# A change to a kernel

A Trainium2 kernel in Tile for eight cores. Each change is traced through the code before it is run; then its result is given, and at the end why.

## The inputs

From the reference program:

~~~python
D_MODEL = 1024
BATCH = 1
SEQ = 2048
DEPTH = 1
GRID_W = 64
CTX_LEN = 256
D_MIX = D_MODEL
RET_HEADS = 4
RET_DK = 128
RET_DV = 128
RET_W = RET_HEADS * RET_DV
RET_CHUNK = 128
ATT_HEADS = 8
ATT_KV_HEADS = 2
ATT_DH = 64
ATT_W = ATT_HEADS * ATT_DH
ATT_BLOCK = 128
WINDOW = 128
ROPE_BASE = 10000.0
EPS = 1e-6
NEG = -1e30
SPLIT_SIZES = (RET_HEADS * RET_DK, RET_HEADS * RET_DK, RET_W, RET_W,
               ATT_W, ATT_KV_HEADS * ATT_DH, ATT_KV_HEADS * ATT_DH, ATT_W)
IN_COLS = 4 * RET_W + 2 * ATT_W + 2 * ATT_KV_HEADS * ATT_DH
kernel_name = "hymba_retention_swa_sink_prefix_dit"
_drawn_inputs = setup_float32
def setup_float32(seed: int = 0) -> dict:
    key = jax.random.key(0)
    ks = jax.random.split(key, 12)
    f32 = jnp.float32
    x = jax.random.normal(ks[0], (BATCH, SEQ, D_MODEL), f32)
    c = jax.random.normal(ks[1], (BATCH, D_MODEL), f32)
    ctx = jax.random.normal(ks[2], (BATCH, CTX_LEN, D_MODEL), f32)
    c_ctx = jax.random.normal(ks[3], (D_MODEL,), f32)
    w_ada = jax.random.normal(ks[4], (DEPTH, D_MODEL, 3 * D_MODEL), f32) * (0.5 * D_MODEL ** -0.5)
    b_ada = jax.random.normal(ks[5], (DEPTH, 3 * D_MODEL), f32) * 0.02
    w_in = jax.random.normal(ks[6], (DEPTH, D_MODEL, IN_COLS), f32) * (D_MODEL ** -0.5)
    base_logit = jnp.log(2.0 ** (5.0 + jnp.arange(RET_HEADS, dtype=f32)) - 1.0)
    ret_decay_logit = base_logit[None, None, :] + 0.1 * jax.random.normal(ks[7], (DEPTH, 2, RET_HEADS), f32)
    ret_gn_w = 1.0 + 0.02 * jax.random.normal(ks[8], (DEPTH, RET_W), f32)
    att_sink = 0.5 * jax.random.normal(ks[9], (DEPTH, ATT_HEADS), f32)
    w_out = jax.random.normal(ks[10], (DEPTH, D_MIX, D_MODEL), f32) * (D_MIX ** -0.5)
    final_norm_w = 1.0 + 0.02 * jax.random.normal(ks[11], (D_MODEL,), f32)
    return {"x": x, "c": c, "ctx": ctx, "c_ctx": c_ctx, "w_ada": w_ada, "b_ada": b_ada,
            "w_in": w_in, "ret_decay_logit": ret_decay_logit, "ret_gn_w": ret_gn_w,
            "att_sink": att_sink, "w_out": w_out, "final_norm_w": final_norm_w}
def setup_float32(seed=0):
    import zlib
    import numpy as np
    out = dict(_drawn_inputs(seed))
    spreads = {}
    factors = {'ctx': 3.282, 'b_ada': 3.832, 'ret_gn_w': 8.0, 'att_sink': 8.0, 'final_norm_w': 2.826}
    for name, (base, spread) in spreads.items():
        noise = np.random.default_rng([zlib.crc32(name.encode()), seed]).standard_normal(out[name].shape)
        drawn = base * np.exp(spread * noise) if base else spread * noise
        out[name] = __import__('jax').numpy.asarray(drawn.astype(out[name].dtype))
    for name, factor in factors.items():
        out[name] = (out[name] * factor).astype(out[name].dtype)
    return out
def setup_inputs():
    return {k: jnp.asarray(v).astype(jnp.bfloat16) for k, v in setup_float32(0).items()}
~~~

## The kernel

This version passes the check below.

~~~python
import numpy as np
import ml_dtypes
import concourse.bass as bass
from concourse import mybir
F32 = mybir.dt.float32
BF = mybir.dt.bfloat16
AF = mybir.ActivationFunctionType
ALU = mybir.AluOpType
AX8 = ("core_a", "core_b", "hbm")
GROUPS = [list(range(8))]
EPS = 1e-6
NEG = -1e30
CQ, CK, CV, CG, CAQ, CAK, CAV, CAG = 0, 512, 1024, 1536, 2048, 2560, 2688, 2816
def input_shard_spec():
    return {
        "x": (None, AX8, None),
        "w_ada": (None, None, AX8),
        "b_ada": (None, AX8),
    }
def _rope_tables():
    pos = np.arange(2048)
    rows, cols = (pos // 64).astype(np.float64), (pos % 64).astype(np.float64)
    def ang(nf):
        inv = 10000.0 ** (-np.arange(nf) / nf)
        return np.concatenate([rows[:, None] * inv, cols[:, None] * inv], axis=-1)
    ar, aa = ang(32), ang(16)
    s = 64.0 ** -0.5
    parts = [
        np.cos(ar), np.sin(ar), -np.sin(ar),
        np.cos(aa) * s, np.sin(aa) * s, -np.sin(aa) * s,
        np.cos(aa), np.sin(aa), -np.sin(aa),
    ]
    t = np.concatenate(parts, axis=-1)
    t = t.reshape(8, 2, 128, t.shape[-1]).transpose(0, 2, 1, 3)
    return np.ascontiguousarray(t).astype(ml_dtypes.bfloat16)
def _mask_tables():
    m = np.zeros((8, 128, 2, 640), np.float32)
    u = np.zeros((8, 128, 2, 2, 128), np.float32)
    i = np.arange(128)[:, None]
    j = np.arange(128)[None, :]
    for c in range(8):
        for b in range(2):
            blk = 2 * c + b
            m[c, :, b, 256:384] = np.where((j >= i) & (blk > 0), 0.0, NEG)
            m[c, :, b, 512:640] = np.where((j <= i) & (blk < 15), 0.0, NEG)
            u[c, :, b, 0] = np.where((i >= j) & (blk > 0), 3e38, 0.0)
            u[c, :, b, 1] = np.where((i <= j) & (blk < 15), 3e38, 0.0)
    t = np.concatenate([m, u.reshape(8, 128, 2, 256)], axis=-1)
    return t.astype(ml_dtypes.bfloat16)
def _small_tables():
    p = np.arange(128, dtype=np.float32)
    t = np.zeros((8, 128, 18), np.float32)
    for c in range(8):
        for tt in range(2):
            for h in range(4):
                t[c, :, tt * 8 + h] = 255 - (128 * tt + p)
                t[c, :, tt * 8 + 4 + h] = 128 * tt + p
            t[c, :, 16 + tt] = (128 * tt + p) if c >= 4 else 255 - (128 * tt + p)
    return t
def kernel(tc, ins, outs):
    nc = tc.nc
    ET = mybir.EngineType
    from contextlib import ExitStack
    pid = nc.partition_id()
    with ExitStack() as st:
        st.enter_context(tc.manual_schedule(engines={ET.PE, ET.Activation, ET.DVE, ET.SP}))
        _body(tc, nc, pid, ins, outs, st)
def _body(tc, nc, pid, ins, outs, st):
    x, ctx = ins["x"], ins["ctx"]
    w_in = ins["w_in"][0].rearrange("(k p) n -> p k n", p=128)
    w_out = ins["w_out"][0].rearrange("(k p) n -> p k n", p=128)
    out = outs[0]
    rope_d = nc.inline_tensor(_rope_tables(), name="rope_tab")
    mask_d = nc.inline_tensor(_mask_tables(), name="mask_tab")
    small_d = nc.inline_tensor(_small_tables(), name="small_tab")
    ident_d = nc.inline_tensor(np.eye(128).astype(ml_dtypes.bfloat16), name="ident_tab")
    P1 = st.enter_context(tc.tile_pool(name="per", bufs=1))
    WK = st.enter_context(tc.tile_pool(name="work", bufs=2))
    PSM = st.enter_context(tc.tile_pool(name="psm", bufs=2, space=bass.MemoryType.PSUM))
    PSS = st.enter_context(tc.tile_pool(name="pss", bufs=2, space=bass.MemoryType.PSUM))
    PST = st.enter_context(tc.tile_pool(name="pst", bufs=2, space=bass.MemoryType.PSUM))
    def mm_tile(shape, dt=F32):
        return PSM.tile(shape, dt, name="mm", tag="mm")
    def tp_tile(shape, dt=BF):
        return PST.tile(shape, dt, name="tp", tag="tp")
    c2 = P1.tile([16, 128], BF, name="c2")
    wada = P1.tile([128, 8, 384], BF, name="wada", tag="w_ag")
    wada_d = ins["w_ada"][0].rearrange("(k p) n -> p k n", p=128)
    ident = P1.tile([128, 128], BF, name="ident")
    lgt = P1.tile([128, 8], BF, name="lgt")
    bada = P1.tile([2, 384], BF, name="bada")
    xt = P1.tile([128, 2, 1024], BF, name="xt")
    x_d = x[0].rearrange("(t p) d -> p t d", p=128)
    nc.sync.dma_start(out=c2[0:8, :], in_=ins["c"][0].rearrange("(k d) -> k d", d=128))
    nc.scalar.dma_start(out=c2[8:16, :], in_=ins["c_ctx"][:].rearrange("(k d) -> k d", d=128))
    nc.sync.dma_start(out=wada[:, 0:4, :], in_=wada_d[:, 0:4, :])
    nc.scalar.dma_start(out=ident[:], in_=ident_d[:])
    nc.sync.dma_start(out=xt[:, 0, :], in_=x_d[:, 0, :])
    nc.scalar.preload_act_table_set("natural_log_exp_and_others")
    nc.sync.dma_start(out=wada[:, 4:8, :], in_=wada_d[:, 4:8, :])
    nc.sync.dma_start(out=bada[:], in_=ins["b_ada"][0:1, :].broadcast_to([2, 384]))
    nc.sync.dma_start(out=xt[:, 1, :], in_=x_d[:, 1, :])
    nc.sync.dma_start(out=lgt[:], in_=ins["ret_decay_logit"][:].rearrange("a d h -> a (d h)").broadcast_to([128, 8]))
    W = {}
    def load_w(name, c0, n):
        w = P1.tile([128, 8, n], BF, name="w_" + name, tag="w_" + name)
        d = nc.sync.dma_start(out=w[:], in_=w_in[:, :, c0:c0 + n])
        W[name] = w
        return d
    load_w("akv", CAK, 256)
    wz = P1.tile([128, 512], BF, name="wz", tag="kvx")
    nc.vector.memset(wz[:], 0.0)
    lnsc = P1.tile([128, 1], F32, name="lnsc")
    nc.vector.memset(lnsc[:], float(-0.5 * np.log(128.0)))
    mhalf = P1.tile([128, 4], F32, name="mhalf")
    nc.vector.memset(mhalf[:], -0.5)
    eps_t = P1.tile([128, 1], F32, name="eps_t")
    nc.vector.memset(eps_t[:], EPS)
    ones2 = P1.tile([2, 128], BF, name="ones2")
    nc.vector.memset(ones2[:], 0.0)
    nc.vector.memset(ones2[0:1, :], 1.0)
    kTa = P1.tile([128, 2, 4, 128], BF, name="kTa")
    ckTa = P1.tile([128, 2, 256], BF, name="ckTa")
    for kk in (kTa[:].rearrange("p g b f -> p g (b f)"), ckTa[:]):
        nc.gpsimd.memset(kk[0:64, 1, :], 0.0)
        nc.gpsimd.memset(kk[0:1, 1, :], 1.0)
        nc.gpsimd.memset(kk[64:128, 0, :], 0.0)
        nc.gpsimd.memset(kk[64:65, 0, :], 1.0)
    va = P1.tile([128, 6, 2, 65], BF, name="va")
    nc.gpsimd.memset(va[:, :, :, 64:65], 1.0)
    qa = P1.tile([128, 2, 8, 128], BF, name="qa")
    nc.gpsimd.memset(qa[:], 0.0)
    dif = P1.tile([128, 384], F32, name="dif")
    nc.gpsimd.iota(dif[:], pattern=[[1, 384]], base=-128, channel_multiplier=-1, allow_small_or_imprecise_dtypes=True)
    iq = P1.tile([128, 2, 256], F32, name="iq")
    nc.gpsimd.iota(iq[:, 0, :], pattern=[[1, 256]], base=1, channel_multiplier=0, allow_small_or_imprecise_dtypes=True)
    nc.gpsimd.iota(iq[:, 1, :], pattern=[[-1, 256]], base=256, channel_multiplier=0, allow_small_or_imprecise_dtypes=True)
    wps = mm_tile([128, 512])
    for i in range(18):
        nc.tensor.matmul(wps[:], lhsT=wz[:, 0:128], rhs=wz[:], start=True, stop=True)
    cs = P1.tile([16, 128], BF, name="cs")
    ce = WK.tile([16, 128], F32, name="sl_e")
    nc.scalar.activation(ce[:], c2[:], AF.Exp, scale=-1.0)
    cl = WK.tile([16, 128], F32, name="sl_l")
    nc.scalar.activation(cl[:], ce[:], AF.Ln, bias=1.0)
    cg = WK.tile([16, 128], BF, name="sl_s")
    nc.scalar.activation(cg[:], cl[:], AF.Exp, scale=-1.0)
    nc.vector.tensor_mul(cs[:], c2[:], cg[:])
    csT_ps = mm_tile([128, 16], BF)
    nc.tensor.transpose(csT_ps[:], cs[:], ident[0:16, 0:16])
    csT = P1.tile([128, 2, 8], BF, name="csT")
    nc.vector.tensor_copy(csT[:].rearrange("p a k -> p (a k)"), csT_ps[:])
    ada_ps = mm_tile([2, 384])
    for k in range(8):
        nc.tensor.matmul(ada_ps[:], lhsT=csT[:, :, k], rhs=wada[:, k, :], start=(k == 0), stop=(k == 7))
    ada_my = P1.tile([2, 384], BF, name="ada_my")
    gate_ins = nc.vector.tensor_add(ada_my[:], ada_ps[:], bada[:])
    ada_all = P1.tile([2, 8, 384], BF, name="ada_all", tag="kvall")
    with tc.collective(replica_groups=GROUPS, shared_outs=[ada_all[:]], sems=1, stream="ada") as cc:
        (rs,) = cc.sems
        inc = cc.remote_dma_broadcast_einops(ada_all[:], ada_my[:], remote_sem=rs, repeat="R p f -> S p R f")
        cc.wait_inc(rs, inc, acquire=[ada_all[:]])
    adaf = ada_all[:].rearrange("p r f -> p (r f)")
    rope = P1.tile([128, 2, 384], BF, name="rope")
    d0 = nc.sync.dma_start(out=rope[:], in_=rope_d[bass.ds(pid, 1)].rearrange("a p t n -> p (a t) n"))
    tc.add_manual_dep(d0.ins, gate_ins.ins.name,
                      mybir.DependencyInfo(mybir.DependencyClass.Sync, mybir.DependencyReason.DATA), reason="ada first")
    wkv = P1.tile([128, 8, 1024], BF, name="wkv", tag="bigA")
    W["rk"], W["rv"] = wkv[:, :, 0:512], wkv[:, :, 512:1024]
    nc.sync.dma_start(out=W["rk"], in_=w_in[:, :, CK:CK + 512])
    small = P1.tile([128, 18], F32, name="small")
    nc.sync.dma_start(out=small[:], in_=small_d[bass.ds(pid, 1), :, :].rearrange("a p n -> p (a n)"))
    nc.sync.dma_start(out=W["rv"], in_=w_in[:, :, CV:CV + 512])
    ct = P1.tile([128, 2, 1024], BF, name="ct", tag="s_ct")
    ctx_d = ctx[0].rearrange("(t p) d -> p t d", p=128)
    nc.sync.dma_start(out=ct[:], in_=ctx_d)
    wqq = P1.tile([128, 8, 1024], BF, name="wqq", tag="bigB")
    W["aq"], W["rq"] = wqq[:, :, 0:512], wqq[:, :, 512:1024]
    nc.sync.dma_start(out=W["aq"], in_=w_in[:, :, CAQ:CAQ + 512])
    hsel = (pid % 4) * 128
    wc = P1.tile([128, 8, 256], BF, name="wc")
    nc.sync.dma_start(out=wc[:, :, 0:128], in_=w_in[:, :, bass.ds(hsel + CK, 128)])
    nc.sync.dma_start(out=wc[:, :, 128:256], in_=w_in[:, :, bass.ds(hsel + CV, 128)])
    nc.sync.dma_start(out=W["rq"], in_=w_in[:, :, CQ:CQ + 512])
    masks = P1.tile([128, 2, 896], BF, name="masks")
    nc.sync.dma_start(out=masks[:], in_=mask_d[bass.ds(pid, 1)].rearrange("a p t n -> p (a t) n"))
    sink = P1.tile([128, 8], BF, name="sink")
    nc.sync.dma_start(out=sink[:], in_=ins["att_sink"][:].broadcast_to([128, 8]))
    load_w("ag", CAG, 512)
    load_w("rg", CG, 512)
    gnw = P1.tile([128, 4], BF, name="gnw")
    nc.sync.dma_start(out=gnw[:], in_=ins["ret_gn_w"][0].rearrange("(k p) -> p k", p=128))
    wo = P1.tile([128, 8, 1024], BF, name="wo")
    nc.sync.dma_start(out=wo[:], in_=w_out)
    fnw = P1.tile([128, 1024], BF, name="fnw")
    nc.sync.dma_start(out=fnw[:], in_=ins["final_norm_w"][:].unsqueeze(0).broadcast_to([128, 1024]))
    def rstd_of(ms, n):
        r = WK.tile([128, n], F32, name="rs_r%d" % n, bufs=4)
        nc.gpsimd.tensor_scalar(out=r[:], in0=ms, scalar1=EPS, scalar2=None, op0=ALU.add)
        nc.gpsimd.tensor_tensor(out=r[:], in0=r[:], in1=mhalf[:, 0:n], op=ALU.pow)
        return r
    def normed(src, t, dve=False):
        sq = WK.tile([128, 1024], BF, name="sq", tag="xn", bufs=4)
        ss = WK.tile([128, 1], F32, name="ss", bufs=4)
        if dve:
            nc.vector.tensor_tensor_reduce(out=sq[:], in0=src[:, t, :], in1=src[:, t, :], scale=1.0, scalar=0.0,
                                           op0=ALU.mult, op1=ALU.add, accum_out=ss[:])
        else:
            nc.scalar.activation(sq[:], src[:, t, :], AF.Square, accum_out=ss[:])
        l = WK.tile([128, 1], F32, name="rs_l", bufs=4)
        nc.scalar.activation(l[:], ss[:], AF.Ln, bias=eps_t[:], scale=1.0 / 1024)
        r = WK.tile([128, 1], F32, name="rs_e", bufs=4)
        nc.scalar.activation(r[:], l[:], AF.Exp, scale=-0.5)
        xn = WK.tile([128, 1024], BF, name="xn", tag="xn", bufs=4)
        nc.vector.tensor_scalar(out=xn[:], in0=src[:, t, :], scalar1=r[:], scalar2=None, op0=ALU.mult)
        return xn
    def transp8(ps, xn):
        for k in range(8):
            nc.tensor.transpose(ps[:, k, :], xn[:, 128 * k:128 * k + 128], ident[:])
    hps = [PSS.tile([128, 8, 128], BF, name="ps_hT", tag="S") for t in range(2)]
    for t in range(2):
        xn = normed(xt, t, dve=(t == 1))
        transp8(hps[t], xn)
    adaT_ps = mm_tile([128, 16, 2], BF)
    for b in range(16):
        nc.tensor.transpose(adaT_ps[:, b, :], adaf[:, 128 * b:128 * b + 128], ident[0:2, 0:2])
    adaT = P1.tile([128, 16, 2], F32, name="adaT")
    nc.vector.tensor_scalar(out=adaT[:, 8:16, :], in0=adaT_ps[:, 8:16, :], scalar1=1.0, scalar2=None, op0=ALU.add)
    nc.vector.tensor_copy(adaT[:, 0:8, :], adaT_ps[:, 0:8, :])
    hT = P1.tile([128, 8, 256], BF, name="hT", tag="hT")
    hcT = P1.tile([128, 8, 256], BF, name="hcT", tag="s_hcT")
    KO = (0, 5, 1, 6, 2, 7, 3, 4)
    def modulate(ps, dst, t, j):
        for k in KO:
            o = dst[:, k, 128 * t:128 * t + 128]
            if k < 5:
                nc.vector.tensor_scalar(out=o, in0=ps[:, k, :], scalar1=adaT[:, 8 + k, j:j + 1],
                                        scalar2=adaT[:, k, j:j + 1], op0=ALU.mult, op1=ALU.add)
            else:
                nc.scalar.activation(o, ps[:, k, :], AF.Identity, scale=adaT[:, 8 + k, j:j + 1],
                                     bias=adaT[:, k, j:j + 1])
    for t in range(2):
        modulate(hps[t], hT, t, 0)
    def proj(name, t, n):
        ps = mm_tile([128, n])
        for k in KO:
            nc.tensor.matmul(ps[:], lhsT=hT[:, k, 128 * t:128 * t + 128], rhs=W[name][:, k, 0:n],
                             start=(k == KO[0]), stop=(k == KO[-1]))
        return ps
    def evac(ps, n):
        ev = WK.tile([128, n], BF, name="ev", tag="ev", bufs=5)
        nc.scalar.copy(ev[:], ps[:])
        return ev
    def rope_apply(dst, src, t, H, d, o):
        cos = rope[:, t, o:o + d].unsqueeze(1).unsqueeze(1).broadcast_to([128, H, 2, d])
        sn = rope[:, t, o + d:o + 3 * d].rearrange("p (s f) -> p s f", s=2).unsqueeze(1).broadcast_to([128, H, 2, d])
        a = WK.tile([128, H, 2, d], BF, name="ra", tag="ra")
        b = WK.tile([128, H, 2, d], BF, name="rb", tag="rb")
        nc.vector.tensor_mul(a[:], src, cos)
        nc.vector.tensor_mul(b[:], src, sn)
        nc.vector.tensor_add(dst[:, :, 0, :], a[:, :, 0, :], b[:, :, 1, :])
        nc.vector.tensor_add(dst[:, :, 1, :], a[:, :, 1, :], b[:, :, 0, :])
    kvx = P1.tile([128, 512], BF, name="kvx", tag="kvx")
    krs = []
    for t in range(2):
        ps = proj("akv", t, 256)
        ev = evac(ps, 256)
        kr = WK.tile([128, 2, 2, 32], BF, name="kr")
        rope_apply(kr[:], ev[:, 0:128].rearrange("p (h s f) -> p h s f", h=2, s=2), t, 2, 32, 288)
        nc.vector.tensor_copy(kvx[:, 256 + 128 * t:384 + 128 * t], ev[:, 128:256])
        krs.append(kr)
    rk = P1.tile([128, 2, 512], BF, name="rk")
    rv = P1.tile([128, 2, 512], BF, name="rv")
    rkT = P1.tile([128, 4, 256], BF, name="rkT")
    def rk_rope(t, ev):
        rope_apply(rk[:, t, :].rearrange("p (h s f) -> p h s f", h=4, s=2),
                   ev[:].rearrange("p (h s f) -> p h s f", h=4, s=2), t, 4, 64, 0)
    def rk_T(t):
        tp = tp_tile([128, 4, 128])
        for h in range(4):
            nc.tensor.transpose(tp[:, h, :], rk[:, t, 128 * h:128 * h + 128], ident[:])
        nc.scalar.copy(rkT[:, :, 128 * t:128 * t + 128], tp[:])
    ps = proj("rk", 0, 512)
    tp = tp_tile([128, 256])
    for t in range(2):
        nc.tensor.transpose(tp[:, 128 * t:128 * t + 128], krs[t][:].rearrange("p h s f -> p (h s f)"), ident[:])
    nc.vector.tensor_copy(kvx[:, 0:256], tp[:])
    gateb = P1.tile([128, 1024], BF, name="gateb")
    for n in range(2):
        g_ps = mm_tile([128, 512])
        nc.tensor.matmul(g_ps[:], lhsT=ones2[:], rhs=adaf[:, 2048 + 512 * n:2048 + 512 * n + 512], start=True, stop=True)
        nc.scalar.copy(gateb[:, 512 * n:512 * n + 512], g_ps[:])
    kvall = P1.tile([128, 8, 512], BF, name="kvall", tag="kvall")
    with tc.collective(replica_groups=GROUPS, shared_outs=[kvall[:]], sems=1, stream="kv") as cc:
        (rs,) = cc.sems
        inc = cc.remote_dma_broadcast_einops(kvall[:], kvx[:], remote_sem=rs, repeat="R p f -> S p R f")
        cc.wait_inc(rs, inc, acquire=[kvall[:]])
    rk_rope(0, evac(ps, 512))
    for g in range(2):
        lo = 64 * g
        nc.vector.tensor_copy(kTa[lo:lo + 64, g, 1:3, :].rearrange("p b f -> p (b f)"), kvx[lo:lo + 64, 0:256])
    nc.vector.tensor_copy(va[:, 3:5, :, 0:64], kvx[:, 256:512].rearrange("p (b g f) -> p b g f", b=2, g=2))
    ps = proj("rv", 0, 512)
    nc.scalar.copy(rv[:, 0, :], ps[:])
    cxn = [normed(ct, 0)]
    ps = proj("rk", 1, 512)
    rk_T(0)
    rk_rope(1, evac(ps, 512))
    lg = P1.tile([128, 8], F32, name="lg")
    ab = P1.tile([128, 8], F32, name="lg_ab")
    nc.scalar.activation(ab[:], lgt[:], AF.Abs)
    e1 = P1.tile([128, 8], F32, name="lg_e")
    nc.scalar.activation(e1[:], ab[:], AF.Exp, scale=-1.0)
    l1 = P1.tile([128, 8], F32, name="lg_l")
    nc.scalar.activation(l1[:], e1[:], AF.Ln, bias=1.0)
    mn = P1.tile([128, 8], F32, name="lg_m")
    nc.vector.tensor_scalar(out=mn[:], in0=lgt[:], scalar1=0.0, scalar2=None, op0=ALU.min)
    nc.vector.tensor_sub(lg[:], mn[:], l1[:])
    dkt = P1.tile([128, 2, 8], F32, name="dkt")
    nc.vector.tensor_mul(dkt[:], small[:, 0:16].rearrange("p (t n) -> p t n", t=2),
                         lg[:].unsqueeze(1).broadcast_to([128, 2, 8]))
    dk = P1.tile([128, 2, 8], BF, name="dk")
    nc.scalar.activation(dk[:], dkt[:], AF.Exp, bias=lnsc[:])
    lgr = P1.tile([128, 1], F32, name="lgr")
    nc.vector.tensor_copy(lgr[:], lg[:, bass.ds(pid, 1)])
    cw = P1.tile([128, 2], F32, name="cw")
    nc.scalar.activation(cw[:], small[:, 16:18], AF.Exp, scale=lgr[:], bias=lnsc[:])
    g256 = P1.tile([128, 1], F32, name="g256")
    nc.scalar.activation(g256[:], lgr[:], AF.Exp, scale=256.0)
    kd = P1.tile([128, 2, 2, 4, 128], BF, name="kd", tag="s_kd")
    def make_kd(t):
        for d in range(2):
            nc.vector.tensor_mul(kd[:, t, d], rk[:, t, :].rearrange("p (h f) -> p h f", h=4),
                                 dk[:, t, 4 * d:4 * d + 4].unsqueeze(2).broadcast_to([128, 4, 128]))
    make_kd(0)
    cxn.append(normed(ct, 1))
    ps = proj("rv", 1, 512)
    rk_T(1)
    nc.scalar.copy(rv[:, 1, :], ps[:])
    make_kd(1)
    cps = [PSS.tile([128, 8, 128], BF, name="ps_hT", tag="S") for t in range(2)]
    for t in range(2):
        transp8(cps[t], cxn[t])
    KV = P1.tile([128, 8, 128], BF, name="KV", tag="t2a")
    for d in range(2):
        ps = mm_tile([128, 4, 128])
        for h in range(4):
            for t in range(2):
                nc.tensor.matmul(ps[:, h, :], lhsT=kd[:, t, d, h, :], rhs=rv[:, t, 128 * h:128 * h + 128],
                                 start=(t == 0), stop=(t == 1))
        nc.scalar.copy(KV[:, 4 * d:4 * d + 4, :], ps[:])
    KVr = P1.tile([128, 8, 128], BF, name="KVr", tag="t2b")
    with tc.collective(replica_groups=GROUPS, shared_outs=[KVr[:]], sems=1, stream="st") as cc:
        (rs,) = cc.sems
        inc = cc.remote_dma_broadcast_einops(KVr[:], KV[:], remote_sem=rs, rearrange="R P S F -> S P R F")
        cc.wait_inc(rs, inc, acquire=[KVr[:]])
    for t in range(2):
        modulate(cps[t], hcT, t, 1)
    aqT = P1.tile([128, 4, 256], BF, name="aqT")
    def aq_rope(t, ev):
        qr = WK.tile([128, 4, 2, 2, 32], BF, name="qr")
        for g in range(2):
            rope_apply(qr[:, :, g], ev[:, 256 * g:256 * g + 256].rearrange("p (h s f) -> p h s f", h=4, s=2),
                       t, 4, 32, 192)
            nc.vector.tensor_copy(qa[:, t, 4 * g:4 * g + 4, 64 * g:64 * g + 64],
                                  qr[:, :, g].rearrange("p h s f -> p h (s f)"))
        return qr
    def aq_T(t, qr):
        tp = tp_tile([128, 4, 128])
        for i in range(4):
            nc.tensor.transpose(tp[:, i, :], qr[:, i].rearrange("p g s f -> p (g s f)"), ident[:])
        nc.scalar.copy(aqT[:, :, 128 * t:128 * t + 128], tp[:])
    ps = proj("aq", 0, 512)
    qr0 = aq_rope(0, evac(ps, 512))
    ps = proj("aq", 1, 512)
    qr1 = aq_rope(1, evac(ps, 512))
    aq_T(0, qr0)
    cps2 = mm_tile([128, 2, 256])
    for t in range(2):
        for k in range(8):
            nc.tensor.matmul(cps2[:, t, :], lhsT=hcT[:, k, 128 * t:128 * t + 128], rhs=wc[:, k, :],
                             start=(k == 0), stop=(k == 7))
    aq_T(1, qr1)
    ckd = P1.tile([128, 2, 128], BF, name="ckd")
    cvs = P1.tile([128, 2, 128], BF, name="cvs")
    for t in range(2):
        nc.scalar.activation(ckd[:, t, :], cps2[:, t, 0:128], AF.Copy, scale=cw[:, t:t + 1])
    nc.vector.tensor_copy(cvs[:], cps2[:, :, 128:256])
    ckps = mm_tile([128, 256])
    for k in range(8):
        nc.tensor.matmul(ckps[:], lhsT=W["akv"][:, k, 0:128], rhs=hcT[:, k, :], start=(k == 0), stop=(k == 7))
    s0_ps = mm_tile([128, 128])
    for t in range(2):
        nc.tensor.matmul(s0_ps[:], lhsT=ckd[:, t, :], rhs=cvs[:, t, :], start=(t == 0), stop=(t == 1))
    for g in range(2):
        lo = 64 * g
        nc.scalar.copy(ckTa[lo:lo + 64, g, :], ckps[lo:lo + 64, :])
    Rs = P1.tile([128, 8, 128], BF, name="Rs", tag="t2c")
    dirb = pid // 4
    def slot(i):
        return dirb * (7 - 2 * i) + i
    nc.vector.tensor_copy(Rs[:, bass.ds(slot(0), 1), :].rearrange("p a f -> p (a f)"), s0_ps[:])
    cvps = mm_tile([128, 2, 2, 64])
    for t in range(2):
        for k in range(8):
            nc.tensor.matmul(cvps[:, t], lhsT=hcT[:, k, 128 * t:128 * t + 128],
                             rhs=W["akv"][:, k, 128:256].rearrange("p (g f) -> p g f", g=2),
                             start=(k == 0), stop=(k == 7))
    nc.scalar.copy(va[:, 0:2, :, 0:64], cvps[:])
    prv, nxt = (pid + 7) % 8, (pid + 1) % 8
    for blk, src, ko, vo in ((0, prv, 128, 384), (3, nxt, 0, 256)):
        for g in range(2):
            lo = 64 * g
            nc.vector.tensor_copy(kTa[lo:lo + 64, g, blk, :],
                                  kvall[lo:lo + 64, bass.ds(src, 1), ko:ko + 128].rearrange("p a f -> p (a f)"))
        nc.vector.tensor_copy(va[:, 2 + blk, :, 0:64],
                              kvall[:, bass.ds(src, 1), vo:vo + 128].rearrange("p a (g f) -> p (a g) f", g=2))
    nsink = P1.tile([128, 8], F32, name="nsink")
    nc.vector.tensor_scalar(out=nsink[:], in0=sink[:], scalar1=-1.0, scalar2=None, op0=ALU.mult)
    DQ = P1.tile([128, 2, 4, 256], BF, name="DQ")
    def make_dq(h):
        for d in range(2):
            nc.scalar.activation(DQ[:, d, h, :], iq[:, d, :], AF.Exp, scale=lg[:, 4 * d + h:4 * d + h + 1])
    nms = [P1.tile([128, 8], F32, name="nm%d" % b) for b in range(2)]
    def pair_max(b, i):
        Ss = []
        for g in range(2):
            lo = 64 * g
            S = PSS.tile([128, 2, 512], F32, name="S", tag="S")
            q = aqT[lo:lo + 64, i, 128 * b:128 * b + 128]
            kk = kTa[lo:lo + 64, g].rearrange("p b f -> p (b f)")
            nc.tensor.matmul(S[:, 0, 0:256], lhsT=q, rhs=ckTa[lo:lo + 64, g, :], start=True, stop=True)
            nc.tensor.matmul(S[:, 0, 256:320], lhsT=q, rhs=kk[:, 128 * b:128 * b + 64], start=True, stop=True)
            nc.tensor.matmul(S[:, 1, 0:320], lhsT=q, rhs=kk[:, 128 * b + 64:128 * b + 384], start=True, stop=True)
            Ss.append(S)
        for g in range(2):
            h = i + 4 * g
            sS = WK.tile([128, 2, 320], BF, name="sS")
            nc.vector.tensor_tensor_reduce(
                out=sS[:], in0=Ss[g][:, :, 0:320], in1=masks[:, b, 0:640].rearrange("p (a f) -> p a f", a=2),
                scale=-1.0, scalar=nsink[:, h:h + 1], op0=ALU.add, op1=ALU.min, accum_out=nms[b][:, h:h + 1])
    qaTs = {}
    def q_aug(b):
        nc.vector.tensor_copy(qa[:, b, 0:4, 64:65], nms[b][:, 0:4].unsqueeze(2))
        nc.vector.tensor_copy(qa[:, b, 4:8, 0:1], nms[b][:, 4:8].unsqueeze(2))
        tp = tp_tile([128, 8, 128])
        for h in range(8):
            nc.tensor.transpose(tp[:, h, :], qa[:, b, h, :], ident[:])
        qT = WK.tile([128, 8, 128], BF, name="qaT")
        nc.scalar.copy(qT[:, 0:4], tp[:, 0:4])
        nc.vector.tensor_copy(qT[:, 4:8], tp[:, 4:8])
        qaTs[b] = qT
    rqT = P1.tile([128, 4, 256], BF, name="rqT")
    rqd = P1.tile([128, 2, 4, 256], BF, name="rqd")
    def rq_rope(t, ev):
        qr = WK.tile([128, 512], BF, name="rqr", tag="ev", bufs=5)
        rope_apply(qr[:].rearrange("p (h s f) -> p h s f", h=4, s=2),
                   ev[:].rearrange("p (h s f) -> p h s f", h=4, s=2), t, 4, 64, 0)
        return qr
    def rq_T(t, qr):
        tp = tp_tile([128, 4, 128])
        for h in range(4):
            nc.tensor.transpose(tp[:, h, :], qr[:, 128 * h:128 * h + 128], ident[:])
        nc.scalar.copy(rqT[:, :, 128 * t:128 * t + 128], tp[:])
    def make_rqd(t):
        for d in range(2):
            nc.vector.tensor_mul(rqd[:, d, :, 128 * t:128 * t + 128], rqT[:, :, 128 * t:128 * t + 128],
                                 DQ[:, d, :, 128 * t:128 * t + 128])
    sgr = P1.tile([128, 2, 512], BF, name="sgr")
    sga = P1.tile([128, 2, 512], BF, name="sga")
    def gate(name, dst, t):
        ps = proj(name, t, 512)
        th = WK.tile([128, 512], BF, name="th", tag="ev", bufs=5)
        nc.scalar.activation(th[:], ps[:], AF.Tanh, scale=0.5)
        nc.vector.scalar_tensor_tensor(out=dst[:, t, :], in0=th[:], scalar=1.0, in1=ps[:], op0=ALU.add, op1=ALU.mult)
    STs = P1.tile([128, 4, 2, 256], BF, name="STs", tag="hT")
    def make_st(h):
        ps = mm_tile([128, 2, 256])
        for jt in range(2):
            nc.tensor.matmul(ps[:, jt, :], lhsT=rkT[:, h, 128 * jt:128 * jt + 128], rhs=rqT[:, h, :], start=True, stop=True)
        for jt in range(2):
            nc.vector.tensor_mul(STs[:, h, jt, :], ps[:, jt, :], DT[:, h, 128 - 128 * jt:384 - 128 * jt])
    Ap = P1.tile([128, 384], F32, name="Ap")
    Bp = P1.tile([128, 384], F32, name="Bp")
    nc.vector.tensor_scalar(out=Ap[:], in0=dif[:], scalar1=0.0, scalar2=None, op0=ALU.max)
    nc.vector.tensor_scalar(out=Bp[:], in0=dif[:], scalar1=-1.0, scalar2=0.0, op0=ALU.mult, op1=ALU.max)
    DT = P1.tile([128, 4, 384], BF, name="DT")
    for h in range(4):
        t1 = WK.tile([128, 384], F32, name="dt1", tag="f2", bufs=2)
        nc.vector.tensor_scalar(out=t1[:], in0=Ap[:], scalar1=lg[:, h:h + 1], scalar2=None, op0=ALU.mult)
        t2 = WK.tile([128, 384], F32, name="dt2", tag="f2", bufs=2)
        nc.vector.scalar_tensor_tensor(out=t2[:], in0=Bp[:], scalar=lg[:, 4 + h:5 + h], in1=t1[:],
                                       op0=ALU.mult, op1=ALU.add)
        nc.scalar.activation(DT[:, h, :], t2[:], AF.Exp, bias=lnsc[:])
    nc.scalar.preload_act_table_set("exp_and_others")
    ps = proj("rq", 0, 512)
    qr0 = rq_rope(0, evac(ps, 512))
    pair_max(0, 0)
    make_dq(0)
    make_dq(1)
    ps = proj("rq", 1, 512)
    qr1 = rq_rope(1, evac(ps, 512))
    rq_T(0, qr0)
    pair_max(0, 1)
    make_dq(2)
    make_dq(3)
    gate("ag", sga, 0)
    rq_T(1, qr1)
    pair_max(0, 2)
    make_rqd(0)
    gate("ag", sga, 1)
    pair_max(0, 3)
    for i in range(7):
        nc.vector.scalar_tensor_tensor(
            out=Rs[:, bass.ds(slot(i + 1), 1), :].rearrange("p a f -> p (a f)"),
            in0=Rs[:, bass.ds(slot(i), 1), :].rearrange("p a f -> p (a f)"),
            scalar=g256[:],
            in1=KVr[:, bass.ds(slot(i), 1), :].rearrange("p a f -> p (a f)"),
            op0=ALU.mult, op1=ALU.add)
    Rm = P1.tile([128, 8, 128], BF, name="Rm", tag="t2a")
    with tc.collective(replica_groups=GROUPS, shared_outs=[Rm[:]], sems=1, stream="st") as cc:
        (rs,) = cc.sems
        inc = cc.remote_dma_broadcast_einops(Rm[:], Rs[:], remote_sem=rs, rearrange="R P S F -> S P R F")
        cc.wait_inc(rs, inc, acquire=[Rm[:]])
    gate("rg", sgr, 0)
    q_aug(0)
    pair_max(1, 0)
    make_rqd(1)
    gate("rg", sgr, 1)
    pair_max(1, 1)
    mx = P1.tile([128, 2, 1024], BF, name="mx", tag="s_ct")
    mT = P1.tile([128, 8, 256], BF, name="mT", tag="s_hcT")
    gnf = P1.tile([128, 4], F32, name="gnf")
    nc.vector.tensor_scalar(out=gnf[:], in0=gnw[:], scalar1=0.5, scalar2=None, op0=ALU.mult)
    def att_scores(b, g, j):
        S = mm_tile([128, 512])
        if j < 2:
            lhs = ckTa[:, g, 128 * j:128 * j + 128]
        else:
            lhs = kTa[:, g, b + j - 2, :]
        nc.tensor.matmul(S[:], lhsT=lhs, rhs=qaTs[b][:, 4 * g:4 * g + 4, :].rearrange("p h q -> p (h q)"),
                         start=True, stop=True)
        PT = WK.tile([128, 4, 128], BF, name="PT", bufs=10)
        nc.scalar.activation(PT[:].rearrange("p h q -> p (h q)"), S[:], AF.Exp)
        if j in (2, 4):
            e = 640 + (128 if j == 4 else 0)
            cap = masks[:, b, e:e + 128].unsqueeze(1).broadcast_to([128, 4, 128])
            nc.vector.tensor_tensor(out=PT[:], in0=PT[:], in1=cap, op=ALU.min)
        return PT
    def att_pv(b, g, PTs):
        o = tp_tile([128, 4, 65], F32)
        for h in range(4):
            for j in range(5):
                nc.tensor.matmul(o[:, h, :], lhsT=PTs[j][:, h, :], rhs=va[:, j if j < 2 else b + j, g, :],
                                 start=(j == 0), stop=(j == 4))
        return o
    def att_out(b, g, o):
        t1 = WK.tile([128, 4], F32, name="at1")
        mcol = qa[:, b, 4 * g:4 * g + 4, 64 - 64 * g:65 - 64 * g].rearrange("p h a -> p (h a)")
        nc.vector.tensor_add(t1[:], mcol, sink[:, 4 * g:4 * g + 4])
        e1 = WK.tile([128, 4], F32, name="ate")
        nc.scalar.activation(e1[:], t1[:], AF.Exp)
        dn = WK.tile([128, 4], F32, name="atd")
        nc.vector.tensor_add(dn[:], e1[:], o[:, :, 64])
        d2 = WK.tile([128, 4], F32, name="atd2")
        nc.vector.tensor_scalar(out=d2[:], in0=dn[:], scalar1=2.0, scalar2=None, op0=ALU.mult)
        ri = WK.tile([128, 4], F32, name="atr")
        nc.vector.reciprocal(ri[:], d2[:])
        ob = WK.tile([128, 4, 64], BF, name="ob")
        nc.vector.tensor_mul(ob[:], o[:, :, 0:64], ri[:].unsqueeze(2).broadcast_to([128, 4, 64]))
        nc.vector.tensor_mul(mx[:, b, 512 + 256 * g:768 + 256 * g], ob[:].rearrange("p h f -> p (h f)"),
                             sga[:, b, 256 * g:256 * g + 256])
    def ret_y(b):
        y = tp_tile([128, 4, 128], F32)
        for h in range(4):
            for jt in range(2):
                nc.tensor.matmul(y[:, h, :], lhsT=STs[:, h, jt, 128 * b:128 * b + 128],
                                 rhs=rv[:, jt, 128 * h:128 * h + 128], start=(jt == 0), stop=False)
            for d in range(2):
                nc.tensor.matmul(y[:, h, :], lhsT=rqd[:, d, h, 128 * b:128 * b + 128], rhs=Rm[:, 4 * d + h, :],
                                 start=False, stop=(d == 1))
        st6 = WK.tile([128, 4, 6], F32, name="st6")
        mv = WK.tile([128, 4, 2], F32, name="mv")
        for h in range(4):
            nc.vector.bn_stats(out=st6[:, h, :], in_=y[:, h, :])
            nc.vector.bn_aggr(out=mv[:, h, :], in_=st6[:, h, :])
        r = rstd_of(mv[:, :, 1], 4)
        return y, mv, r
    def ret_out(b, y, mv, r):
        yn = WK.tile([128, 4, 128], BF, name="yn")
        for h in range(4):
            nc.vector.tensor_scalar(out=yn[:, h, :], in0=y[:, h, :], scalar1=mv[:, h, 0:1], scalar2=r[:, h:h + 1],
                                    op0=ALU.subtract, op1=ALU.mult)
        nc.vector.tensor_mul(mx[:, b, 0:512], yn[:].rearrange("p h f -> p (h f)"), sgr[:, b, :])
    def mix_T(b, half):
        tp = tp_tile([128, 4, 128])
        for k in range(4):
            kk = 4 * half + k
            nc.tensor.transpose(tp[:, k, :], mx[:, b, 128 * kk:128 * kk + 128], ident[:])
        if half == 0:
            for k in range(4):
                nc.vector.tensor_scalar(out=mT[:, k, 128 * b:128 * b + 128], in0=tp[:, k, :],
                                        scalar1=gnf[:, k:k + 1], scalar2=None, op0=ALU.mult)
        else:
            nc.scalar.copy(mT[:, 4:8, 128 * b:128 * b + 128], tp[:])
    fin = P1.tile([128, 2, 1024], BF, name="fin", tag="s_kd")
    out_v = out[0].rearrange("(r t p) d -> p r t d", r=8, t=2)
    def out_proj(b):
        z = WK.tile([128, 1024], BF, name="z", tag="xn", bufs=4)
        zf = WK.tile([128, 1024], BF, name="zf", tag="xn", bufs=4)
        ss = WK.tile([128, 2], F32, name="fss")
        for n in range(2):
            sl = slice(512 * n, 512 * n + 512)
            ps = mm_tile([128, 512])
            for k in range(8):
                nc.tensor.matmul(ps[:], lhsT=mT[:, k, 128 * b:128 * b + 128], rhs=wo[:, k, sl],
                                 start=(k == 0), stop=(k == 7))
            t1 = WK.tile([128, 512], BF, name="zt", tag="ev", bufs=5)
            nc.vector.tensor_mul(t1[:], ps[:], gateb[:, sl])
            nc.vector.tensor_add(z[:, sl], t1[:], xt[:, b, sl])
            sq = WK.tile([128, 512], BF, name="zsq", tag="ev", bufs=5)
            nc.scalar.activation(sq[:], z[:, sl], AF.Square, scale=1.0 / 32, accum_out=ss[:, n:n + 1])
            nc.vector.tensor_mul(zf[:, sl], z[:, sl], fnw[:, sl])
        s1 = WK.tile([128, 1], F32, name="fs1")
        nc.vector.tensor_add(s1[:], ss[:, 0:1], ss[:, 1:2])
        return zf, rstd_of(s1[:], 1)
    def finish(b, zf, r):
        nc.vector.tensor_scalar(out=fin[:, b, :], in0=zf[:], scalar1=r[:], scalar2=None, op0=ALU.mult)
        every = P1.tile([128, 8, 1024], BF, name="every", tag="big" + "AB"[b])
        with tc.collective(replica_groups=GROUPS, shared_outs=[every[:]], sems=1, stream="o%d" % b) as cc:
            (rs,) = cc.sems
            inc = cc.remote_dma_broadcast_einops(every[:], fin[:, b, :], remote_sem=rs, repeat="R p f -> S p R f")
            cc.wait_inc(rs, inc, acquire=[every[:]])
        nc.sync.dma_start(out=out_v[:, :, b, :], in_=every[:])
    P00 = [att_scores(0, 0, j) for j in range(5)]
    make_st(0)
    make_st(1)
    pair_max(1, 2)
    P01 = [att_scores(0, 1, j) for j in range(3)]
    o00 = att_pv(0, 0, P00)
    pair_max(1, 3)
    P01 += [att_scores(0, 1, j) for j in range(3, 5)]
    make_st(2)
    make_st(3)
    att_out(0, 0, o00)
    q_aug(1)
    o01 = att_pv(0, 1, P01)
    att_out(0, 1, o01)
    y0 = ret_y(0)
    P10 = [att_scores(1, 0, j) for j in range(5)]
    mix_T(0, 1)
    ret_out(0, *y0)
    o10 = att_pv(1, 0, P10)
    P11 = [att_scores(1, 1, j) for j in range(2)]
    mix_T(0, 0)
    att_out(1, 0, o10)
    P11 += [att_scores(1, 1, j) for j in range(2, 5)]
    z0 = out_proj(0)
    finish(0, *z0)
    o11 = att_pv(1, 1, P11)
    att_out(1, 1, o11)
    y1 = ret_y(1)
    mix_T(1, 1)
    ret_out(1, *y1)
    mix_T(1, 0)
    z1 = out_proj(1)
    finish(1, *z1)
~~~

## The check

Each version is built for the chip and then run in the instruction-level simulator with its race detector on. The run must end, and the outputs must be finite and agree with the reference within bounds. A version can fail by a data race, a semaphore race, a deadlock, NaN or inf, wrong values, a read of memory that it has not written, or a refusal by the build. The simulator fills memory that was never written with NaN and refuses most reads of bytes that still belong to an earlier tile. Tile gives a tile its slot at its first write; tiles of one tag take their slots in the order in which the code first writes them, while other ready work may be reordered; a deadlock over slots is found when the kernel is built.

## Change 1, to the kernel above

~~~diff
--- before.py
+++ after.py
@@ -2,12 +2,14 @@
 import ml_dtypes
 import concourse.bass as bass
 from concourse import mybir
+from concourse.libnrt import PhysicalAddress, get_dma_mask_from_physical, logical_to_physical_core_id
 F32 = mybir.dt.float32
 BF = mybir.dt.bfloat16
 AF = mybir.ActivationFunctionType
 ALU = mybir.AluOpType
 AX8 = ("core_a", "core_b", "hbm")
 GROUPS = [list(range(8))]
+ARMS = 128
 EPS = 1e-6
 NEG = -1e30
 CQ, CK, CV, CG, CAQ, CAK, CAV, CAG = 0, 512, 1024, 1536, 2048, 2560, 2688, 2816
@@ -65,7 +67,17 @@
     with ExitStack() as st:
         st.enter_context(tc.manual_schedule(engines={ET.PE, ET.Activation, ET.DVE, ET.SP}))
         _body(tc, nc, pid, ins, outs, st)
+def _peer(arm, r):
+    return PhysicalAddress.from_phys(logical_to_physical_core_id(arm.logical - arm.logical % 8 + r))
+def _mask(src, dst):
+    return get_dma_mask_from_physical(src.phys % 128, dst.phys % 128)
+def _send(cc, arm, r, out_ap, in_ap, sem):
+    to = _peer(arm, r)
+    cc.remote_dma(out_ap, in_ap, remote_sem=sem, pid=to.pnc, routing_id=to.rid, dma_engine_mask=_mask(arm.pa, to))
+def _inc(arm, r):
+    return bin(_mask(_peer(arm, r), arm.pa)).count("1")
 def _body(tc, nc, pid, ins, outs, st):
+    ET = mybir.EngineType
     x, ctx = ins["x"], ins["ctx"]
     w_in = ins["w_in"][0].rearrange("(k p) n -> p k n", p=128)
     w_out = ins["w_out"][0].rearrange("(k p) n -> p k n", p=128)
@@ -155,7 +167,7 @@
         nc.tensor.matmul(ada_ps[:], lhsT=csT[:, :, k], rhs=wada[:, k, :], start=(k == 0), stop=(k == 7))
     ada_my = P1.tile([2, 384], BF, name="ada_my")
     gate_ins = nc.vector.tensor_add(ada_my[:], ada_ps[:], bada[:])
-    ada_all = P1.tile([2, 8, 384], BF, name="ada_all", tag="kvall")
+    ada_all = P1.tile([2, 8, 384], BF, name="ada_all")
     with tc.collective(replica_groups=GROUPS, shared_outs=[ada_all[:]], sems=1, stream="ada") as cc:
         (rs,) = cc.sems
         inc = cc.remote_dma_broadcast_einops(ada_all[:], ada_my[:], remote_sem=rs, repeat="R p f -> S p R f")
@@ -178,9 +190,6 @@
     W["aq"], W["rq"] = wqq[:, :, 0:512], wqq[:, :, 512:1024]
     nc.sync.dma_start(out=W["aq"], in_=w_in[:, :, CAQ:CAQ + 512])
     hsel = (pid % 4) * 128
-    wc = P1.tile([128, 8, 256], BF, name="wc")
-    nc.sync.dma_start(out=wc[:, :, 0:128], in_=w_in[:, :, bass.ds(hsel + CK, 128)])
-    nc.sync.dma_start(out=wc[:, :, 128:256], in_=w_in[:, :, bass.ds(hsel + CV, 128)])
     nc.sync.dma_start(out=W["rq"], in_=w_in[:, :, CQ:CQ + 512])
     masks = P1.tile([128, 2, 896], BF, name="masks")
     nc.sync.dma_start(out=masks[:], in_=mask_d[bass.ds(pid, 1)].rearrange("a p t n -> p (a t) n"))
@@ -216,8 +225,8 @@
         return xn
     def transp8(ps, xn):
         for k in range(8):
-            nc.tensor.transpose(ps[:, k, :], xn[:, 128 * k:128 * k + 128], ident[:])
-    hps = [PSS.tile([128, 8, 128], BF, name="ps_hT", tag="S") for t in range(2)]
+            nc.tensor.transpose(ps[:, k // 5, k, :], xn[:, 128 * k:128 * k + 128], ident[:])
+    hps = [PSS.tile([128, 2, 8, 128], BF, name="ps_hT", tag="S") for t in range(2)]
     for t in range(2):
         xn = normed(xt, t, dve=(t == 1))
         transp8(hps[t], xn)
@@ -234,10 +243,10 @@
         for k in KO:
             o = dst[:, k, 128 * t:128 * t + 128]
             if k < 5:
-                nc.vector.tensor_scalar(out=o, in0=ps[:, k, :], scalar1=adaT[:, 8 + k, j:j + 1],
+                nc.vector.tensor_scalar(out=o, in0=ps[:, 0, k, :], scalar1=adaT[:, 8 + k, j:j + 1],
                                         scalar2=adaT[:, k, j:j + 1], op0=ALU.mult, op1=ALU.add)
             else:
-                nc.scalar.activation(o, ps[:, k, :], AF.Identity, scale=adaT[:, 8 + k, j:j + 1],
+                nc.scalar.activation(o, ps[:, 1, k, :], AF.Identity, scale=adaT[:, 8 + k, j:j + 1],
                                      bias=adaT[:, k, j:j + 1])
     for t in range(2):
         modulate(hps[t], hT, t, 0)
@@ -260,14 +269,14 @@
         nc.vector.tensor_mul(b[:], src, sn)
         nc.vector.tensor_add(dst[:, :, 0, :], a[:, :, 0, :], b[:, :, 1, :])
         nc.vector.tensor_add(dst[:, :, 1, :], a[:, :, 1, :], b[:, :, 0, :])
-    kvx = P1.tile([128, 512], BF, name="kvx", tag="kvx")
+    kvx = P1.tile([128, 2, 2, 128], BF, name="kvx", tag="kvx")
     krs = []
     for t in range(2):
         ps = proj("akv", t, 256)
         ev = evac(ps, 256)
         kr = WK.tile([128, 2, 2, 32], BF, name="kr")
         rope_apply(kr[:], ev[:, 0:128].rearrange("p (h s f) -> p h s f", h=2, s=2), t, 2, 32, 288)
-        nc.vector.tensor_copy(kvx[:, 256 + 128 * t:384 + 128 * t], ev[:, 128:256])
+        nc.vector.tensor_copy(kvx[:, t, 1, :], ev[:, 128:256])
         krs.append(kr)
     rk = P1.tile([128, 2, 512], BF, name="rk")
     rv = P1.tile([128, 2, 512], BF, name="rv")
@@ -284,22 +293,25 @@
     tp = tp_tile([128, 256])
     for t in range(2):
         nc.tensor.transpose(tp[:, 128 * t:128 * t + 128], krs[t][:].rearrange("p h s f -> p (h s f)"), ident[:])
-    nc.vector.tensor_copy(kvx[:, 0:256], tp[:])
+    nc.vector.tensor_copy(kvx[:, :, 0, :], tp[:].rearrange("p (b f) -> p b f", b=2))
     gateb = P1.tile([128, 1024], BF, name="gateb")
     for n in range(2):
         g_ps = mm_tile([128, 512])
         nc.tensor.matmul(g_ps[:], lhsT=ones2[:], rhs=adaf[:, 2048 + 512 * n:2048 + 512 * n + 512], start=True, stop=True)
         nc.scalar.copy(gateb[:, 512 * n:512 * n + 512], g_ps[:])
-    kvall = P1.tile([128, 8, 512], BF, name="kvall", tag="kvall")
-    with tc.collective(replica_groups=GROUPS, shared_outs=[kvall[:]], sems=1, stream="kv") as cc:
+    halo = P1.tile([128, 2, 256], BF, name="halo")
+    with tc.collective(replica_groups=GROUPS, shared_outs=[halo[:]], sems=1, stream="kv") as cc:
         (rs,) = cc.sems
-        inc = cc.remote_dma_broadcast_einops(kvall[:], kvx[:], remote_sem=rs, repeat="R p f -> S p R f")
-        cc.wait_inc(rs, inc, acquire=[kvall[:]])
+        for arm in tc.SwitchCoreId([ET.Pool], n=ARMS):
+            r = arm.logical % 8
+            for b, to in ((0, (r + 7) % 8), (1, (r + 1) % 8)):
+                _send(cc, arm, to, halo[:, 1 - b, :], kvx[:, b].rearrange("p a f -> p (a f)"), rs)
+            cc.wait_inc(rs, _inc(arm, (r + 7) % 8) + _inc(arm, (r + 1) % 8), acquire=[halo[:]])
     rk_rope(0, evac(ps, 512))
     for g in range(2):
         lo = 64 * g
-        nc.vector.tensor_copy(kTa[lo:lo + 64, g, 1:3, :].rearrange("p b f -> p (b f)"), kvx[lo:lo + 64, 0:256])
-    nc.vector.tensor_copy(va[:, 3:5, :, 0:64], kvx[:, 256:512].rearrange("p (b g f) -> p b g f", b=2, g=2))
+        nc.vector.tensor_copy(kTa[lo:lo + 64, g, 1:3, :], kvx[lo:lo + 64, :, 0, :])
+    nc.vector.tensor_copy(va[:, 3:5, :, 0:64], kvx[:, :, 1, :].rearrange("p b (g f) -> p b g f", g=2))
     ps = proj("rv", 0, 512)
     nc.scalar.copy(rv[:, 0, :], ps[:])
     cxn = [normed(ct, 0)]
@@ -338,7 +350,7 @@
     rk_T(1)
     nc.scalar.copy(rv[:, 1, :], ps[:])
     make_kd(1)
-    cps = [PSS.tile([128, 8, 128], BF, name="ps_hT", tag="S") for t in range(2)]
+    cps = [PSS.tile([128, 2, 8, 128], BF, name="ps_hT", tag="S") for t in range(2)]
     for t in range(2):
         transp8(cps[t], cxn[t])
     KV = P1.tile([128, 8, 128], BF, name="KV", tag="t2a")
@@ -375,17 +387,18 @@
     ps = proj("aq", 1, 512)
     qr1 = aq_rope(1, evac(ps, 512))
     aq_T(0, qr0)
-    cps2 = mm_tile([128, 2, 256])
-    for t in range(2):
-        for k in range(8):
-            nc.tensor.matmul(cps2[:, t, :], lhsT=hcT[:, k, 128 * t:128 * t + 128], rhs=wc[:, k, :],
-                             start=(k == 0), stop=(k == 7))
+    cps2 = mm_tile([128, 2, 2, 128])
+    for n, w in ((0, "rk"), (1, "rv")):
+        for t in range(2):
+            for k in range(8):
+                nc.tensor.matmul(cps2[:, n, t, :], lhsT=hcT[:, k, 128 * t:128 * t + 128],
+                                 rhs=W[w][:, k, bass.ds(hsel, 128)], start=(k == 0), stop=(k == 7))
     aq_T(1, qr1)
     ckd = P1.tile([128, 2, 128], BF, name="ckd")
     cvs = P1.tile([128, 2, 128], BF, name="cvs")
     for t in range(2):
-        nc.scalar.activation(ckd[:, t, :], cps2[:, t, 0:128], AF.Copy, scale=cw[:, t:t + 1])
-    nc.vector.tensor_copy(cvs[:], cps2[:, :, 128:256])
+        nc.scalar.activation(ckd[:, t, :], cps2[:, 0, t, :], AF.Copy, scale=cw[:, t:t + 1])
+    nc.vector.tensor_copy(cvs[:], cps2[:, 1])
     ckps = mm_tile([128, 256])
     for k in range(8):
         nc.tensor.matmul(ckps[:], lhsT=W["akv"][:, k, 0:128], rhs=hcT[:, k, :], start=(k == 0), stop=(k == 7))
@@ -407,14 +420,11 @@
                              rhs=W["akv"][:, k, 128:256].rearrange("p (g f) -> p g f", g=2),
                              start=(k == 0), stop=(k == 7))
     nc.scalar.copy(va[:, 0:2, :, 0:64], cvps[:])
-    prv, nxt = (pid + 7) % 8, (pid + 1) % 8
-    for blk, src, ko, vo in ((0, prv, 128, 384), (3, nxt, 0, 256)):
+    for blk in range(2):
         for g in range(2):
             lo = 64 * g
-            nc.vector.tensor_copy(kTa[lo:lo + 64, g, blk, :],
-                                  kvall[lo:lo + 64, bass.ds(src, 1), ko:ko + 128].rearrange("p a f -> p (a f)"))
-        nc.vector.tensor_copy(va[:, 2 + blk, :, 0:64],
-                              kvall[:, bass.ds(src, 1), vo:vo + 128].rearrange("p a (g f) -> p (a g) f", g=2))
+            nc.vector.tensor_copy(kTa[lo:lo + 64, g, 3 * blk, :], halo[lo:lo + 64, blk, 0:128])
+        nc.vector.tensor_copy(va[:, 2 + 3 * blk, :, 0:64], halo[:, blk, 128:256].rearrange("p (g f) -> p g f", g=2))
     nsink = P1.tile([128, 8], F32, name="nsink")
     nc.vector.tensor_scalar(out=nsink[:], in0=sink[:], scalar1=-1.0, scalar2=None, op0=ALU.mult)
     DQ = P1.tile([128, 2, 4, 256], BF, name="DQ")
@@ -517,7 +527,7 @@
             scalar=g256[:],
             in1=KVr[:, bass.ds(slot(i), 1), :].rearrange("p a f -> p (a f)"),
             op0=ALU.mult, op1=ALU.add)
-    Rm = P1.tile([128, 8, 128], BF, name="Rm", tag="t2a")
+    Rm = P1.tile([128, 8, 128], BF, name="Rm")
     with tc.collective(replica_groups=GROUPS, shared_outs=[Rm[:]], sems=1, stream="st") as cc:
         (rs,) = cc.sems
         inc = cc.remote_dma_broadcast_einops(Rm[:], Rs[:], remote_sem=rs, rearrange="R P S F -> S P R F")
@@ -629,9 +639,13 @@
         every = P1.tile([128, 8, 1024], BF, name="every", tag="big" + "AB"[b])
         with tc.collective(replica_groups=GROUPS, shared_outs=[every[:]], sems=1, stream="o%d" % b) as cc:
             (rs,) = cc.sems
-            inc = cc.remote_dma_broadcast_einops(every[:], fin[:, b, :], remote_sem=rs, repeat="R p f -> S p R f")
-            cc.wait_inc(rs, inc, acquire=[every[:]])
-        nc.sync.dma_start(out=out_v[:, :, b, :], in_=every[:])
+            for arm in tc.SwitchCoreId([ET.Pool], n=ARMS):
+                r = arm.logical % 8
+                _send(cc, arm, 0, every[:, r, :], fin[:, b, :], rs)
+                if r == 0:
+                    cc.wait_inc(rs, sum(_inc(arm, k) for k in range(8)), acquire=[every[:]])
+        with tc.If(pid == 0):
+            nc.sync.dma_start(out=out_v[:, :, b, :], in_=every[:])
     P00 = [att_scores(0, 0, j) for j in range(5)]
     make_st(0)
     make_st(1)
~~~

### Trace

1. The diff, hunk by hunk.
   - Imports `PhysicalAddress`, `get_dma_mask_from_physical`, `logical_to_physical_core_id`; adds `ARMS = 128`, `_peer`, `_mask`, `_send`, `_inc`, and `ET` in `_body`.
   - `ada_all` leaves tag `kvall`.
   - `wc` and its two loads go.
   - `transp8`, `hps`, `cps`, `modulate`: PSUM tiles become `[128, 2, 8, 128]` BF in tag `S`.
   - `kvx` becomes `[128, 2, 2, 128]`, indexed (block, k/v, column).
   - `kvall` is replaced by `halo [128, 2, 256]`; stream `kv` sends to two neighbours only.
   - `cps2` becomes `[128, 2, 2, 128]`, with weights from `W["rk"]`, `W["rv"]` at a register offset.
   - The `kTa`/`va` edge copies read `halo`.
   - `Rm` leaves tag `t2a`.
   - `finish` sends to core 0 only, and `tc.If(pid == 0)` guards the output DMA.

2. SBUF space per partition. Removed: `kvall` slot 8*512*2 = 8192 and `wc` 8*256*2 = 4096. Added: `ada_all` 8*384*2 = 6144, `halo` 1024, `Rm` 2048. The net is -3072 bytes, so space does not grow. `kvx` is still 1024 bytes and shares its tag with `wz`, read by the warm-up matmuls well before.

3. PSUM size. One `hps` tile is 2*8*128*2 = 4096 bytes, two banks. The old users of tag `S`, `[128, 2, 512]` F32, are also 4096 bytes, so the slot does not grow. Pools: 2 + 4 + 2 = 8 banks. A write of `ps[:, k // 5, k, :]` goes for k=0 to bank 0 byte 0, for k=4 to bank 0 byte 1024, for k=5 to bank 1 byte 1280, and for k=7 to bank 1 byte 1792, ending at 2048. No transpose crosses a bank.

4. Does `modulate` read where the transposes wrote? For `k < 5` VectorE reads `ps[:, 0, k, :]`; otherwise ScalarE reads `ps[:, 1, k, :]`. k=4 is half 0 on both sides and k=5 half 1 on both. The unwritten parts, half 0 for k=5..7 and half 1 for k=0..4, are read by nobody. The Trainium skill's PSUM page forbids two engines in one bank and quadrant at once; the split now puts VectorE and ScalarE in different banks of a tile, so this part is safer than before. Even runs of 128 two-byte elements also satisfy that page's pairing rule for transposes.

5. Layout of `kvx`. V: `kvx[:, t, 1, :]` takes `ev[:, 128:256]`. K: `kvx[:, :, 0, :]` takes `tp` split as `(b f)`, so b=0 is columns 0..127, the transpose of t=0. Local readers: `kTa[lo:lo+64, g, 1:3, :]` is [64, 2, 128] against `kvx[lo:lo+64, :, 0, :]`, also [64, 2, 128]. `va[:, 3:5, :, 0:64]` is [128, 2, 2, 64] against `p b (g f)`, which matches. Every byte of `kvx` is written before the sends.

6. Direction of the halo. Core 3, b=0: goes to core 2 as `halo[:, 1, :]`; b=1: goes to core 4 as `halo[:, 0, :]`. So core 3 receives core 2's second block in `halo[:, 0]` and core 4's first block in `halo[:, 1]`. The copies place `halo` 0 in `kTa` block 0 and `va` 2, and `halo` 1 in `kTa` block 3 and `va` 5 (`2 + 3 * blk`). The old loop used src `prv`, ko 128, vo 384 for block 0, which is the same second block, and `nxt`, 0, 256 for block 3. At the ends, core 0 gets core 7's data and core 7 gets core 0's; `blk > 0` and `blk < 15` in the masks cap those at zero, and the bytes are finite. Within 256 columns, k is 0:128 and v is 128:256, as `p a f -> p (a f)` packs them. Closed.

7. Semaphore count of `kv`. Receiver core 3 waits for `_inc(arm, 2) + _inc(arm, 4)`, each the bit count of `_mask(_peer(arm, k), arm.pa)`. Sender 2 uses `_mask(arm.pa, to)` with `to` core 3: the same arguments in the same order. Can one sender's increments meet the wait alone? The wait is for the sum of both, each sender posts once, and the total needs every increment. The Trainium skill's DMA page warns that a partial count says nothing of landed data; the full sum avoids that. That one engine posts exactly one increment in `remote_dma` is inside the library and left out; the explicit mask is built around that count.

8. Does a sender write `halo` before the receiver is ready? `halo` has a slot of its own with no earlier tenant, and `shared_outs=[halo[:]]` is given as in the other collectives. The DVE reads come after `acquire=[halo[:]]`. No earlier data can be overwritten.

9. Deadlock on Pool. Each arm issues both sends and then waits. No send depends on a receive, so a ring of eight cores cannot close a cycle: every core's sends depend only on its own `kvx`. The `st` and `o` streams follow in the same program order on all cores.

10. `cps2`. Size 2*2*128*4 = 2048 bytes, one bank, in tag `mm`. Four groups run one after the other: (n,t) = (0,0), (0,1), (1,0), (1,1), eight matmuls each, start at k=0. A later start clears bits of the bank, yet the earlier group has already finished and its data stays, so nothing is lost. The offset `hsel` is 0, 128, 256 or 384, with 128 columns inside the 512 of `W["rk"]`/`W["rv"]`. The old loads took `hsel + CK` and `hsel + CV`, the same columns. `ckd` reads `cps2[:, 0, t, :]`; `cvs` [128, 2, 128] reads `cps2[:, 1]`. The moving operand's register offset is in the free dimension with partitions from dim 0, which is legal in form; `pid` comes from `nc.partition_id()` and was used by register on SP and DVE. Whether PE holds it too is not printed; the call names no engine.

11. Lifetime of `wkv`. Its last reads move later, to `cps2`, and its slot `bigA` next holds `every` of b=0. That is written in `finish(0)`, after scores and output projection that depend on `Rs` from `ckd`/`cvs`. PE program order and the tile release cover this on core 0, and every sender writes only core 0's `every`, whose readiness the collective's `shared_outs` announces.

12. `ada_all` and `Rm`. Both merely gain slots of their own. `adaf` is still read by the transposes and gate matmuls. `KV` in `t2a` and `Rm` no longer share, which removes a wait only.

13. `finish`. Each core r sends `fin[:, b, :]`, [128, 1024], to `every[:, r, :]` on core 0, core 0 itself included. Core 0 waits for the sum over k = 0..7 of `_inc(arm, k)`: all eight senders, all bits. Cores 1..7 neither wait nor receive. Then `tc.If(pid == 0)` lets only core 0 read `every`, so the unwritten `every` of the others is never read. On core 0 all eight slices are written, r=0 to r=7, and `out_v[:, :, b, :]` takes [128, 8, 1024]. Over b=0 and b=1 the whole `out` is covered.

14. Does core 0's wait on Pool block others? `ret_y(1)` uses `rstd_of` on gpsimd, which may sit behind the wait. The other cores' `o0` sends need nothing of core 0's later work beyond the ready signal already given, so the wait ends.

15. Is the output of cores 1..7 compared? Before, each core wrote the full `out`; now only core 0 does. The check's reading of per-core outputs is left out of the printed lines. If all copies are compared, the unwritten ones would fail; the explicit guard and the gather to core 0 do not decide it. This is the main open point.

16. Weighing. Layouts, directions, bank splits, counts and lifetimes all agree. The riskiest new access is core 0's read of `every`, closed by `cc.wait_inc(rs, sum(_inc(arm, k) for k in range(8)), acquire=[every[:]])`; the riskiest unseen facts are the output convention and the increments of `remote_dma`. No printed line shows a fault, so the forecast is a pass.

Verdict before the run: it passes the check (chance of passing: 70 in 100).

### Result

The version passed the check.

## Why change 1 passed

A near version read memory that it had not written, or went out of bounds:

~~~text
concourse.bass_interp.WorkerFailure: Worker process crashed during simulation: 2 (exit code 1), 4 (exit code 1), 5 (exit code 1), 6 (exit code 1), 7 (exit code 1), 8 (exit code 1)
Worker 2 raised RuntimeError: Attempt to read data for sbuf tensor every_1657 (id: 221) accessed memory that's potentially conflicting with
- wkv_216 (line 180, id: 32)
(The other workers' errors are in this exception's `raised`, and on stderr.)
~~~

From that version to this one:

~~~diff
--- before.py
+++ after.py
@@ -645,5 +645,6 @@
                 if r == 0:
                     cc.wait_inc(rs, sum(_inc(arm, k) for k in range(8)), acquire=[every[:]])
-        nc.sync.dma_start(out=out_v[:, :, b, :], in_=every[:])
+        with tc.If(pid == 0):
+            nc.sync.dma_start(out=out_v[:, :, b, :], in_=every[:])
     P00 = [att_scores(0, 0, j) for j in range(5)]
     make_st(0)
~~~

The easiest place to break was `finish`. After the change only core 0 receives: `_send(cc, arm, 0, every[:, r, :], fin[:, b, :], rs)` targets core 0 from every core. `every` of b=0 takes tag `bigA`, the slot of `wkv`. On cores 1 to 7 nothing ever writes it, so those bytes still belong to `wkv`.

The near version stored `every` unguarded on every core. The message names that pair: a read of `every_1657` conflicting with `wkv_216`. Workers 2, 4, 5, 6, 7 and 8 crashed. Worker 1 is not listed, likely core 0, whose `every` is filled; worker 3 is not listed either, and the printed text does not say why.

`with tc.If(pid == 0):` keeps the read on the one core that has all eight slices. There the count orders it: `sum(_inc(arm, k) for k in range(8))` with `acquire=[every[:]]`. The settled fact is that `wait_inc` executes nothing; the store, a later read of `every`, waits for the largest total over the arms, and the join pads the others.

The deciding rule, that most reads of bytes still belonging to an earlier tile are refused, comes from the check's statement, and the message shows it for the store's read of `every`. That core 0's store alone satisfies the check is shown by the pass.

On a chip. No chip run of this version is shown, and a pass in the simulator leaves that open.

The trace in hindsight. The forecast was right. Step 13 decided it: `tc.If(pid == 0)` keeps cores 1..7 from reading `every`.

Step 9 is false in "Each arm issues both sends and then waits": `cc.wait_inc` here only declares a count and holds no engine. Step 14 is false in "core 0's wait on Pool" and "may sit behind the wait": there is no such Pool wait; later accesses of `every` wait. The absence of deadlock stands without either. Step 9's "depend only on its own `kvx`" also leaves out the collective's ready signals, for which peers wait. In step 11 only the output projection depends on `Rs`, through `Rm`; the scores do not. Step 4's "safer than before" overstates it: Tile already serializes two engines in one bank of a tile, and the split only lets them overlap.

The space sum recounts to -3072 bytes. Step 7's "built around that count", step 11's "announces" and step 10's register on PE rested on unseen code. The pass settles step 10's build question, the counts in the simulator, and step 15: core 0's output suffices.

To carry over. When a broadcast becomes a gather to one core, check that every later read of the receive tile is confined to that core, above all where the tile reuses another tile's slot.
